# A change to a kernel

A Trainium2 kernel in Tile for eight cores. Each change is traced through the code before it is run; then its result is given, and at the end why.

## The reference

~~~python
import math
import jax, jax.numpy as jnp
from jax import lax
import numpy as np
D_MODEL = 1024
BATCH = 1
SEQ = 1024
DEPTH = 1
HEAD_DIM = 64
N_ATTN_HEADS = 8
ATTN_WIDTH = N_ATTN_HEADS * HEAD_DIM
LRU_WIDTH = D_MODEL - ATTN_WIDTH
N_LRU_BLOCKS = 8
LRU_BLOCK = LRU_WIDTH // N_LRU_BLOCKS
MIX_WIDTH = ATTN_WIDTH + LRU_WIDTH
IN_WIDTH = 3 * ATTN_WIDTH + 2 * LRU_WIDTH
CONV_WIDTH = 4
LRU_C = 8.0
D_FF = 4 * D_MODEL
BLOCK_Q = 128
EPS = 1e-6
kernel_name = 'hymba_style_rglru_stickbreaking_block'
def rms_norm(x, g):
    xf = x.astype(jnp.float32)
    y = xf * lax.rsqrt(jnp.mean(xf * xf, axis=-1, keepdims=True) + EPS)
    return (y * g.astype(jnp.float32)).astype(x.dtype)
def causal_depthwise_conv(u, w, b):
    S = u.shape[1]
    up = jnp.pad(u, ((0, 0), (CONV_WIDTH - 1, 0), (0, 0)))
    out = b
    for k in range(CONV_WIDTH):
        out = out + up[:, k:k + S] * w[k]
    return out
def _linear_rec_combine(left, right):
    a1, b1 = left
    a2, b2 = right
    return a1 * a2, a2 * b1 + b2
def rg_lru(u, w_rg, b_rg, w_ig, b_ig, lam):
    B, S, _ = u.shape
    ub = u.reshape(B, S, N_LRU_BLOCKS, LRU_BLOCK)
    r = jax.nn.sigmoid(jnp.einsum('bsnc,ncd->bsnd', ub, w_rg) + b_rg.reshape(N_LRU_BLOCKS, LRU_BLOCK))
    i = jax.nn.sigmoid(jnp.einsum('bsnc,ncd->bsnd', ub, w_ig) + b_ig.reshape(N_LRU_BLOCKS, LRU_BLOCK))
    r = r.reshape(B, S, LRU_WIDTH).astype(jnp.float32)
    i = i.reshape(B, S, LRU_WIDTH).astype(jnp.float32)
    log_a = -LRU_C * r * jax.nn.softplus(-lam.astype(jnp.float32))
    a = jnp.exp(log_a)
    mult = jnp.sqrt(-jnp.expm1(2.0 * log_a))
    bterm = mult * (i * u.astype(jnp.float32))
    _, h = lax.associative_scan(_linear_rec_combine, (a, bterm), axis=1)
    return h.astype(u.dtype)
def stick_breaking_attention(q, k, v):
    S = q.shape[1]
    scale = 1.0 / math.sqrt(HEAD_DIM)
    qf = q.astype(jnp.float32)
    kf = k.astype(jnp.float32)
    vf = v.astype(jnp.float32)
    outs = []
    for blk in range(S // BLOCK_Q):
        q0 = blk * BLOCK_Q
        end = q0 + BLOCK_Q
        z = jnp.einsum('bqhd,bkhd->bhqk', qf[:, q0:end], kf[:, :end]) * scale
        qpos = q0 + jnp.arange(BLOCK_Q)[:, None]
        kpos = jnp.arange(end)[None, :]
        mask = kpos < qpos
        log_one_minus = jnp.where(mask, jax.nn.log_sigmoid(-z), 0.0)
        suffix = lax.cumsum(log_one_minus, axis=3, reverse=True) - log_one_minus
        log_w = jax.nn.log_sigmoid(z) + suffix
        w = jnp.where(mask, jnp.exp(log_w), 0.0)
        outs.append(jnp.einsum('bhqk,bkhd->bqhd', w, vf[:, :end]))
    return jnp.concatenate(outs, axis=1).astype(v.dtype)
def hybrid_mixer(h, w_in, conv_w, conv_b, w_rg, b_rg, w_ig, b_ig, lam, q_norm_g, k_norm_g, w_out):
    B, S, _ = h.shape
    proj = h @ w_in
    q, k, v, xl, gl = jnp.split(proj, [ATTN_WIDTH, 2 * ATTN_WIDTH, 3 * ATTN_WIDTH, 3 * ATTN_WIDTH + LRU_WIDTH], axis=-1)
    q = rms_norm(q.reshape(B, S, N_ATTN_HEADS, HEAD_DIM), q_norm_g)
    k = rms_norm(k.reshape(B, S, N_ATTN_HEADS, HEAD_DIM), k_norm_g)
    v = v.reshape(B, S, N_ATTN_HEADS, HEAD_DIM)
    attn = stick_breaking_attention(q, k, v).reshape(B, S, ATTN_WIDTH)
    xl = causal_depthwise_conv(xl, conv_w, conv_b)
    lru = rg_lru(xl, w_rg, b_rg, w_ig, b_ig, lam) * jax.nn.gelu(gl)
    return jnp.concatenate([attn, lru], axis=-1) @ w_out
def sq_relu_mlp(h, w_up, w_down):
    return jnp.square(jax.nn.relu(h @ w_up)) @ w_down
def setup_float32(seed: int = 0) -> dict:
    key = jax.random.key(0)
    ks = jax.random.split(key, 17)
    f32 = jnp.float32
    nrm = lambda kk, shape, s: jax.random.normal(kk, shape, f32) * s
    a0 = jax.random.uniform(ks[10], (DEPTH, LRU_WIDTH), f32, minval=0.9, maxval=0.999)
    return {
        'x': jax.random.normal(ks[0], (BATCH, SEQ, D_MODEL), f32),
        'norm1_g': 1.0 + nrm(ks[1], (DEPTH, D_MODEL), 0.02),
        'w_in': nrm(ks[2], (DEPTH, D_MODEL, IN_WIDTH), D_MODEL ** -0.5),
        'conv_w': nrm(ks[3], (DEPTH, CONV_WIDTH, LRU_WIDTH), CONV_WIDTH ** -0.5),
        'conv_b': nrm(ks[4], (DEPTH, LRU_WIDTH), 0.01),
        'w_rg': nrm(ks[5], (DEPTH, N_LRU_BLOCKS, LRU_BLOCK, LRU_BLOCK), LRU_BLOCK ** -0.5),
        'b_rg': nrm(ks[6], (DEPTH, LRU_WIDTH), 0.01),
        'w_ig': nrm(ks[7], (DEPTH, N_LRU_BLOCKS, LRU_BLOCK, LRU_BLOCK), LRU_BLOCK ** -0.5),
        'b_ig': nrm(ks[8], (DEPTH, LRU_WIDTH), 0.01),
        'lru_lambda': jnp.log(a0) - jnp.log1p(-a0),
        'q_norm_g': 1.0 + nrm(ks[11], (DEPTH, HEAD_DIM), 0.02),
        'k_norm_g': 1.0 + nrm(ks[12], (DEPTH, HEAD_DIM), 0.02),
        'w_out': nrm(ks[13], (DEPTH, MIX_WIDTH, D_MODEL), MIX_WIDTH ** -0.5),
        'norm2_g': 1.0 + nrm(ks[14], (DEPTH, D_MODEL), 0.02),
        'w_up': nrm(ks[15], (DEPTH, D_MODEL, D_FF), D_MODEL ** -0.5),
        'w_down': nrm(ks[16], (DEPTH, D_FF, D_MODEL), D_FF ** -0.5),
    }
def reference_float32(x, norm1_g, w_in, conv_w, conv_b, w_rg, b_rg, w_ig, b_ig, lru_lambda, q_norm_g, k_norm_g, w_out, norm2_g, w_up, w_down):
    for l in range(DEPTH):
        h = rms_norm(x, norm1_g[l])
        x = x + hybrid_mixer(h, w_in[l], conv_w[l], conv_b[l], w_rg[l], b_rg[l], w_ig[l], b_ig[l],
                             lru_lambda[l], q_norm_g[l], k_norm_g[l], w_out[l])
        h = rms_norm(x, norm2_g[l])
        x = x + sq_relu_mlp(h, w_up[l], w_down[l])
    return x
_drawn_inputs = setup_float32
def setup_float32(seed=0):
    import zlib
    import numpy as np
    out = dict(_drawn_inputs(seed))
    spreads = {}
    factors = {'norm1_g': 4.154,
     'conv_b': 5.414,
     'b_rg': 33.672,
     'b_ig': 31.594,
     'q_norm_g': 8.0,
     'k_norm_g': 8.0,
     'norm2_g': 9.248}
    for name, (base, spread) in spreads.items():
        noise = np.random.default_rng([zlib.crc32(name.encode()), seed]).standard_normal(out[name].shape)
        drawn = base * np.exp(spread * noise) if base else spread * noise
        out[name] = __import__('jax').numpy.asarray(drawn.astype(out[name].dtype))
    for name, factor in factors.items():
        out[name] = (out[name] * factor).astype(out[name].dtype)
    return out
def setup_inputs():
    return {k: jnp.asarray(v).astype(jnp.bfloat16) for k, v in setup_float32(0).items()}
def reference(**inputs):
    out = reference_float32(**{k: v.astype(jnp.float32) for k, v in inputs.items()})
    return jax.tree.map(lambda v: v.astype(jnp.bfloat16), out)
~~~

## The kernel

This version passes the check below.

~~~python
from contextlib import ExitStack
import concourse.bass as bass
import concourse.tile as tile
from concourse import replica_groups as rg
from concourse import mybir
F32 = mybir.dt.float32
BF16 = mybir.dt.bfloat16
ALU = mybir.AluOpType
ACT = mybir.ActivationFunctionType
AX = mybir.AxisListType
_N_CORES = 8
EPS = 1e-6
ALL = ("core_a", "core_b", "hbm")
def input_shard_spec():
    return {
        "conv_w": (None, None, ALL),
        "conv_b": (None, ALL),
        "b_rg": (None, ALL),
        "b_ig": (None, ALL),
        "lru_lambda": (None, ALL),
        "w_rg": (None, ALL, None, None),
        "w_ig": (None, ALL, None, None),
        "w_out": (None, None, "hbm"),
        "w_up": (None, None, "hbm"),
        "w_down": (None, "hbm", None),
    }
def rev(ap):
    a = [list(d) for d in ap.ap]
    step, num = a[-1]
    a[-1] = [-step, num]
    return bass.AP(tensor=ap.tensor, offset=ap.offset + step * (num - 1), ap=a)
def kernel(tc, ins, outs):
    nc = tc.nc
    out = outs[0][0]
    x = ins["x"][0]
    w_in = ins["w_in"][0]
    w_out = ins["w_out"][0]
    w_up = ins["w_up"][0]
    w_down = ins["w_down"][0]
    V, S, G, T, Y = nc.vector, nc.scalar, nc.gpsimd, nc.tensor, nc.sync
    with ExitStack() as es:
        cst = es.enter_context(tc.sbuf_pool(name="cst", bufs=1))
        l1 = es.enter_context(tc.sbuf_pool(name="l1", bufs=1))
        wk = es.enter_context(tc.sbuf_pool(name="wk", bufs=2))
        sm = es.enter_context(tc.sbuf_pool(name="sm", bufs=2))
        ps = es.enter_context(tc.psum_pool(name="ps", bufs=2))
        pid_y = Y.partition_id()
        es.enter_context(tc.manual_schedule())
        S.preload_act_table_set("sigmoid_and_others")
        hT = [cst.tile([128, 8, 8, 64], BF16, name=f"hT{c}") for c in range(2)]
        mixr = [cst.tile([128, 8, 128], BF16, name=f"mixr{c}") for c in range(2)]
        wz = l1.tile([128, 512], BF16, tag="fin", name="wz")
        V.memset(wz[:], 0.0)
        ident = cst.tile([128, 128], BF16, name="ident")
        mask = cst.tile([128, 128], BF16, name="mask")
        G.memset(ident[:], 1.0)
        G.memset(mask[:], 0.0)
        G.affine_select(out=ident[:], in_=ident[:], pattern=[[-1, 128]], compare_op=ALU.is_equal, fill=0.0, base=0, channel_multiplier=1)
        G.affine_select(out=mask[:], in_=mask[:], pattern=[[-1, 128]], compare_op=ALU.is_gt, fill=-1e30, base=0, channel_multiplier=1)
        mhalf = cst.tile([128, 4], F32, name="mhalf")
        V.memset(mhalf[:], -0.5)
        lnb = cst.tile([128, 1], F32, name="lnb")
        V.memset(lnb[:], 1e-18)
        Ib = []
        for b in range(2):
            t = cst.tile([128, 1025], F32, name=f"I{b}")
            V.memset(t[:, 1024:1025], 1.0)
            Ib.append(t)
        X = [cst.tile([128, 259], BF16, name=f"X{c}") for c in range(2)]
        V.memset(X[0][64:128, 0:3], 0.0)
        wrg = cst.tile([128, 128], BF16, name="wrg")
        wig = cst.tile([128, 128], BF16, name="wig")
        V.memset(wrg[:], 0.0)
        V.memset(wig[:], 0.0)
        xown = l1.tile([128, 1024], BF16, tag="x2b", name="xown")
        for c in range(2):
            Y.dma_start(out=xown[c * 64:(c + 1) * 64, :], in_=x[bass.ds(pid_y * 64 + c * 512, 64), :])
        prow1 = cst.tile([8, 128], BF16, name="prow1")
        Y.dma_start(out=prow1[:], in_=ins["norm1_g"][0].rearrange("(r c) -> r c", c=128))
        win = cst.tile([128, 8, 5, 64], BF16, name="win")
        w_in_v = w_in.rearrange("(k p) c -> p k c", p=128)
        for j in (3, 4, 0, 1, 2):
            Y.dma_start(out=win[:, :, j, :], in_=w_in_v[:, :, bass.ds(pid_y * 64 + j * 512, 64)])
        def dup(ap):
            r = ap.shape[0]
            return ap.unsqueeze(1).to_broadcast([r, 2, 64])
        prow = cst.tile([18, 128], BF16, name="prow")
        def prd(a, b):
            return prow[a:b, :].rearrange("r (h c) -> r h c", h=2)
        for r, nm in ((12, "conv_b"), (13, "b_rg"), (14, "b_ig"), (15, "lru_lambda"), (16, "q_norm_g"), (17, "k_norm_g")):
            G.dma_start(out=prd(r, r + 1), in_=dup(ins[nm][:, :]))
        Y.dma_start(out=prd(8, 12), in_=dup(ins["conv_w"][0]))
        own = (pid_y % 2) * 512
        half = [own, 512 - own]
        for e in range(2):
            Y.dma_start(out=prow[4 * e:4 * e + 4, :], in_=ins["norm2_g"][0, bass.ds(half[e], 512)].rearrange("(r c) -> r c", c=128))
        for t, nm in ((wrg, "w_rg"), (wig, "w_ig")):
            for h in range(2):
                Y.dma_start(out=t[h * 64:(h + 1) * 64, h * 64:(h + 1) * 64], in_=ins[nm][0, 0])
        res = [hT[c][:].rearrange("p r k t -> p r (k t)") for c in range(2)]
        x2s = [cst.tile([128, 512], BF16, name=f"x2s{c}") for c in range(2)]
        dns = [cst.tile([128, 512], BF16, name=f"dns{c}") for c in range(2)]
        shared = [t[:] for t in hT + mixr + x2s + dns]
        cc = es.enter_context(tc.collective(replica_groups=[list(range(8))], shared_outs=shared, sems=12))
        sems = list(cc.sems)
        def warm(n, nm):
            t = ps.tile([128, 512], F32, tag="z", name=nm)
            for _ in range(n):
                T.matmul(t[:], lhsT=wz[:, 0:128], rhs=wz[:], start=True, stop=True)
        warm(8, "warm0")
        ss = cst.tile([128, 4], F32, name="ss")
        jk = [sm.tile([128, 512], BF16, tag="sq", name=f"jk{b}") for b in range(2)]
        S.activation(jk[0][:], xown[:, 0:512], ACT.Square, accum_out=ss[:, 0:1])
        V.scalar_tensor_tensor(out=jk[1][:], in0=xown[:, 512:1024], scalar=1.0, in1=xown[:, 512:1024], op0=ALU.mult, op1=ALU.mult, accum_out=ss[:, 1:2])
        V.tensor_tensor(out=ss[:, 2:3], in0=ss[:, 0:1], in1=ss[:, 1:2], op=ALU.add)
        V.tensor_scalar(out=ss[:, 2:3], in0=ss[:, 2:3], scalar1=1.0 / 1024, scalar2=EPS, op0=ALU.mult, op1=ALU.add)
        G.tensor_tensor(out=ss[:, 3:4], in0=ss[:, 2:3], in1=mhalf[:, 0:1], op=ALU.pow)
        dg = cst.tile([128, 128], BF16, name="dg")
        V.tensor_scalar(out=dg[:], in0=ident[:], scalar1=ss[:, 3:4], scalar2=None, op0=ALU.mult)
        hown = l1.tile([128, 2, 8, 64], BF16, tag="h2", name="hown")
        hps = [ps.tile([128, 4, 2, 64], F32, tag="mm", bufs=3, name=f"hps{b}") for b in range(2)]
        for k in range(8):
            T.matmul(hps[k // 4][:, k % 4].rearrange("p c t -> p (c t)"), lhsT=xown[:, k * 128:(k + 1) * 128], rhs=dg[:], start=True, stop=True)
        pp1_ps = ps.tile([128, 8], BF16, tag="ms", bufs=1, name="pp1_ps")
        T.transpose(pp1_ps[:], prow1[:], ident[0:8, 0:8])
        warm(4, "warm1")
        pp_ps = ps.tile([128, 18], BF16, tag="ms", bufs=1, name="pp_ps")
        T.transpose(pp_ps[:], prow[:], ident[0:18, 0:18])
        warm(8, "warm2")
        for c in range(2):
            V.tensor_copy(out=hown[:, c, 0:4, :], in_=hps[0][:, :, c, :])
            S.copy(hown[:, c, 4:8, :], hps[1][:, :, c, :])
            inc = cc.remote_dma_broadcast_einops(hT[c][:].rearrange("p r k t -> p r (k t)"), hown[:, c].rearrange("p k t -> p (k t)"), remote_sem=sems[c], repeat="R p f -> S p R f")
            cc.wait_inc(sems[c], inc, acquire=[hT[c][:]])
        scr3 = cst.tile([1, 4], F32, name="scr3")
        scr2 = cst.tile([1, 4], F32, name="scr2")
        scr = cst.tile([1, 8], BF16, name="scr")
        xo = [cst.tile([128, 512], BF16, name=f"xo{c}") for c in range(2)]
        wo = cst.tile([128, 8, 512], BF16, name="wo")
        wu = cst.tile([128, 8, 2048], BF16, name="wu")
        wd = cst.tile([128, 16, 1024], BF16, name="wd")
        def load_wu(n):
            for e in range(2):
                Y.dma_start(out=wu[:, 4 * e:4 * e + 4, n * 512:(n + 1) * 512], in_=w_up[bass.ds(half[e], 512), n * 512:(n + 1) * 512].rearrange("(k p) f -> p k f", p=128))
        def load_wd(e, q):
            Y.dma_start(out=wd[:, 8 * q:8 * q + 8, e * 512:(e + 1) * 512], in_=w_down[q * 1024:(q + 1) * 1024, bass.ds(half[e], 512)].rearrange("(m p) d -> p m d", p=128))
        def late_weights():
            Y.dma_start(out=scr2[:], in_=live["st", 1, 0][0:1, 0, :])
            load_wu(3)
        def last_weights():
            Y.dma_start(out=scr3[:], in_=live["x2", 0][0:1, 0:4])
            for e in (1, 0):
                for q in range(2):
                    load_wd(e, q)
        pp1 = cst.tile([128, 8], F32, name="pp1")
        V.tensor_copy(out=pp1[:], in_=pp1_ps[:])
        for k in range(8):
            V.tensor_scalar(out=win[:, k], in0=win[:, k], scalar1=pp1[:, k:k + 1], scalar2=None, op0=ALU.mult)
        pp = cst.tile([128, 18], F32, name="pp")
        V.tensor_copy(out=pp[:], in_=pp_ps[:])
        gqk = cst.tile([128, 1], F32, name="gqk")
        bh = cst.tile([128, 2], F32, name="bh")
        dcv = cst.tile([128, 4, 128], BF16, name="dcv")
        sp2 = cst.tile([128, 1], F32, name="sp2")
        nsp4 = cst.tile([128, 1], F32, name="nsp4")
        def params():
            V.tensor_tensor(out=gqk[:], in0=pp[:, 16:17], in1=pp[:, 17:18], op=ALU.mult)
            V.tensor_scalar(out=bh[:], in0=pp[:, 13:15], scalar1=0.5, scalar2=None, op0=ALU.mult)
            for k in range(4):
                V.tensor_scalar(out=dcv[:, k, :], in0=ident[:], scalar1=pp[:, 8 + k:9 + k], scalar2=None, op0=ALU.mult)
            S.activation(sp2[:], pp[:, 15:16], ACT.Softplus, scale=-1.0)
            S.preload_act_table_set("sigmoid_and_others")
            V.tensor_scalar(out=sp2[:], in0=sp2[:], scalar1=2.0, scalar2=None, op0=ALU.mult)
            V.tensor_scalar(out=nsp4[:], in0=sp2[:], scalar1=-2.0, scalar2=None, op0=ALU.mult)
        vt = cst.tile([128, 8, 64], BF16, name="vt")
        qT = cst.tile([64, 1024], BF16, name="qT")
        kT = cst.tile([64, 1024], BF16, name="kT")
        mix = [cst.tile([128, 4, 2, 128], BF16, name=f"mix{c}") for c in range(2)]
        gls = [cst.tile([128, 256], BF16, name=f"gl{c}") for c in range(2)]
        carry = cst.tile([128, 4], F32, name="carry")
        live = {}
        def hr(c, *hs):
            for h in hs:
                t = wk.tile([128, 8, 4, 64], BF16, tag="hr", name=f"hr{c}{h}")
                V.tensor_copy(out=t[:], in_=hT[c][:, 4 * h:4 * h + 4].rearrange("p r k t -> p k r t"))
                live["hr", c, h] = t
        def xg_mm(c, k0=0, k1=8):
            if k0 == 0:
                live["xg", c] = ps.tile([128, 512], F32, tag="mm", bufs=3, name=f"xg{c}")
            xg = live["xg", c]
            for k in range(k0, k1):
                T.matmul(xg[:], lhsT=win[:, k, 3:5, :].rearrange("p j c -> p (j c)"), rhs=hT[c][:, :, k, :], start=(k == 0), stop=(k == 7))
        def xg_ev(c):
            Xc, xg = X[c], live["xg", c]
            V.tensor_copy(out=Xc[0:64, 0:259], in_=xg[0:64, 253:512])
            if c == 0:
                V.tensor_copy(out=X[1][64:128, 0:3], in_=xg[0:64, 509:512])
        def xg_ev2(c):
            Xc, xg = X[c], live["xg", c]
            S.copy(Xc[64:128, 3:259], xg[0:64, 0:256])
            S.copy(gls[c][0:64, :], xg[64:128, 256:512])
            S.copy(gls[c][64:128, :], xg[64:128, 0:256])
        def qkv_mm(c, h, *tiles):
            i = 4 * c + 2 * h
            t = live["hr", c, h]
            if ("pj", c, h) not in live:
                live["pj", c, h] = ps.tile([128, 2, 256], F32, tag="mm", bufs=3, name=f"pj{i}")
            pj = live["pj", c, h]
            for a in tiles or range(2):
                for k in range(8):
                    T.matmul(pj[:, a, 0:192], lhsT=t[:, k, 2 * a:2 * a + 2, :].rearrange("p r t -> p (r t)"), rhs=win[:, k, 0:3, :].rearrange("p j c -> p (j c)"), start=(k == 0), stop=(k == 7))
        def qkv_sq(c, h):
            i = 4 * c + 2 * h
            pj = live["pj", c, h]
            sq = sm.tile([128, 2, 128], F32, tag="sq", name=f"sq{i}")
            S.activation(sq[:], pj[:, :, 0:128], ACT.Square)
            live["sq", c, h] = sq
        def qkv_v(c, h):
            i = 4 * c + 2 * h
            S.copy(vt[:, i:i + 2, :], live["pj", c, h][:, :, 128:192])
        def qkv_st(c, h):
            i = 4 * c + 2 * h
            st = sm.tile([128, 2, 4], F32, tag="st", name=f"st{i}")
            V.tensor_reduce(out=st[:, 0, :], in_=live["sq", c, h][:].rearrange("p a (j b) -> p (a j) b", j=2), axis=AX.X, op=ALU.add)
            V.tensor_scalar(out=st[:, 0, :], in0=st[:, 0, :], scalar1=64.0 * EPS, scalar2=None, op0=ALU.add)
            live["st", c, h] = st
        def qkv_pow(c, h):
            st = live["st", c, h]
            G.tensor_tensor(out=st[:, 1, :], in0=st[:, 0, :], in1=mhalf[:], op=ALU.pow)
        def qk_n(c, h):
            i = 4 * c + 2 * h
            pj, st = live["pj", c, h], live["st", c, h]
            qk = sm.tile([128, 2, 2, 64], BF16, tag="qk", name=f"qk{i}")
            V.tensor_tensor(out=qk[:], in0=pj[:, :, 0:128].rearrange("p a (j b) -> p a j b", j=2), in1=st[:, 1, :].rearrange("p (a j) -> p a j", a=2).unsqueeze(3).to_broadcast([128, 2, 2, 64]), op=ALU.mult)
            live["qk", c, h] = qk
        def qk_t(c, h):
            i = 4 * c + 2 * h
            qk = live["qk", c, h]
            qkT = ps.tile([128, 2, 128], BF16, tag="ms", bufs=1, name=f"qkT{i}")
            live["qkT", c, h] = qkT
            for a in range(2):
                T.transpose(qkT[:, a, :], qk[:, a].rearrange("p j b -> p (j b)"), ident[:])
            V.tensor_scalar(out=qT[:, i * 128:(i + 2) * 128], in0=qkT[0:64].rearrange("p a t -> p (a t)"), scalar1=gqk[0:64, :], scalar2=None, op0=ALU.mult)
        def k_ev(c, h):
            i = 4 * c + 2 * h
            qkT = live["qkT", c, h]
            S.copy(kT[:, i * 128:(i + 2) * 128], qkT[64:128].rearrange("p a t -> p (a t)"))
        def Z(i):
            n = (i + 1) * 128
            s = wk.tile([128, 1024], F32, tag="s", name=f"s{i}")
            for k0 in range(0, n, 512):
                m = min(512, n - k0)
                z = ps.tile([128, 512], F32, tag="z", name=f"z{i}_{k0}")
                last = k0 + m == n
                T.matmul(z[:, 0:m], lhsT=qT[:, i * 128:(i + 1) * 128], rhs=kT[:, k0:k0 + m], start=True, stop=not last)
                if last:
                    T.matmul(z[:, m - 128:m], lhsT=ident[:], rhs=mask[:], start=False, stop=True)
                live["z", i, k0] = z
            live["s", i] = s
        def SG(i):
            n = (i + 1) * 128
            for k0 in range(0, n, 512):
                m = min(512, n - k0)
                S.activation(live["s", i][:, k0:k0 + m], live["z", i, k0][:, 0:m], ACT.Sigmoid, scale=-8.0)
        def SC(i):
            n = (i + 1) * 128
            o = 1024 - n
            I = Ib[i % 2]
            sr = rev(live["s", i][:, 0:n])
            V.tensor_tensor_scan(out=rev(I[:, o:1024]), data0=sr, data1=sr, initial=1.0, op0=ALU.mult, op1=ALU.min)
            w = wk.tile([128, 1024], BF16, tag="w", name=f"w{i}")
            G.tensor_tensor(out=w[:, 0:n], in0=I[:, o + 1:1025], in1=I[:, o:1024], op=ALU.subtract)
            live["w", i] = w
        def W(i):
            w = live["w", i]
            tp = ps.tile([128, 8, 128], BF16, tag="tp", name=f"wtp{i}")
            for k in range(i + 1):
                T.transpose(tp[:, k, :], w[:, k * 128:(k + 1) * 128], ident[:])
            live["wtp", i] = tp
        def WE(i, eng=None):
            tp = live["wtp", i]
            wT = wk.tile([128, 8, 128], BF16, tag="wT", name=f"wT{i}")
            if eng is V:
                V.tensor_copy(out=wT[:, 0:i + 1], in_=tp[:, 0:i + 1])
            else:
                S.copy(wT[:, 0:i + 1], tp[:, 0:i + 1])
            live["wT", i] = wT
        def PV(i):
            c, wT = i // 4, live["wT", i]
            po = ps.tile([64, 128], F32, tag="ms", bufs=1, name=f"po{i}")
            for k in range(i + 1):
                T.matmul(po[:], lhsT=vt[:, k, :], rhs=wT[:, k, :], start=(k == 0), stop=(k == i))
            live["po", i] = po
        def MX(i):
            c, po = i // 4, live["po", i]
            S.copy(mix[c][0:64, i % 4, :, :], po[:].unsqueeze(1).to_broadcast([64, 2, 128]))
        def lt(nm, c, dt=F32):
            t = l1.tile([128, 256], dt, tag=nm, name=f"{nm}{c}")
            live[nm, c] = t
            return t
        def lru_u(c):
            gl, Xc = gls[c][:], X[c]
            u_ps = ps.tile([128, 256], F32, tag="z", name=f"u_ps{c}")
            for k in range(4):
                T.matmul(u_ps[:], lhsT=dcv[:, k, :], rhs=Xc[:, k:k + 256], start=(k == 0), stop=(k == 3))
            u = lt("u", c, BF16)
            S.activation(u[:], u_ps[:], ACT.Identity, bias=pp[:, 12:13])
        def lru_g2(c):
            gl = gls[c][:]
            g2 = lt("g2", c)
            S.activation(g2[:], gl, ACT.Square, scale=0.044715 ** 0.5)
            V.scalar_tensor_tensor(out=g2[:], in0=g2[:], scalar=1.0, in1=gl, op0=ALU.add, op1=ALU.mult)
        def lru_g(c):
            u = live["u", c]
            ri = ps.tile([128, 2, 256], F32, tag="z", name=f"ri{c}")
            T.matmul(ri[:, 0, :], lhsT=wrg[:], rhs=u[:], start=True, stop=True)
            T.matmul(ri[:, 1, :], lhsT=wig[:], rhs=u[:], start=True, stop=True)
            live["ri", c] = ri
        def lru_r(c):
            ri = live["ri", c]
            S.activation(lt("tr", c)[:], ri[:, 0, :], ACT.Tanh, bias=bh[:, 0:1], scale=0.5)
            S.activation(lt("ti", c)[:], ri[:, 1, :], ACT.Tanh, bias=bh[:, 1:2], scale=0.5)
        def lru_t(c):
            S.activation(lt("th", c)[:], live["tr", c][:], ACT.Tanh, bias=sp2[:], scale=sp2[:])
        def lru_tg(c):
            tg = lt("tg", c)
            S.activation(tg[:], live["g2", c][:], ACT.Tanh, scale=(2.0 / 3.141592653589793) ** 0.5)
        def lru_v(c):
            b = lt("b", c)
            V.scalar_tensor_tensor(out=b[:], in0=live["ti", c][:], scalar=1.0, in1=live["u", c][:], op0=ALU.add, op1=ALU.mult)
        def lru_vg(c):
            tg = live["tg", c]
            V.scalar_tensor_tensor(out=tg[:], in0=tg[:], scalar=1.0, in1=gls[c][:], op0=ALU.add, op1=ALU.mult)
        def lru_e(c):
            th, l1t, l2t, a, sq = live["th", c], lt("l1t", c), lt("l2t", c), lt("a", c), lt("sqt", c)
            S.preload_act_table_set("natural_log_exp_and_others")
            S.activation(l1t[:], th[:], ACT.Ln, bias=lnb[:])
            S.activation(l2t[:], th[:], ACT.Ln, bias=1.0)
            S.activation(a[:], live["tr", c][:], ACT.Exp, scale=nsp4[:], bias=nsp4[:])
        def lru_e2(c):
            l1t, l2t = live["l1t", c], live["l2t", c]
            V.scalar_tensor_tensor(out=l1t[:], in0=l1t[:], scalar=0.5, in1=l2t[:], op0=ALU.mult, op1=ALU.subtract)
        def lru_f(c):
            S.activation(live["sqt", c][:], live["l1t", c][:], ACT.Exp)
        def tanh_set():
            S.preload_act_table_set("sigmoid_and_others")
        def lru_h(c):
            a, b, sq, tg = live["a", c], live["b", c], live["sqt", c], live["tg", c]
            V.scalar_tensor_tensor(out=b[:], in0=b[:], scalar=0.5, in1=sq[:], op0=ALU.mult, op1=ALU.mult)
            h = lt("h", c)
            init = 0.0 if c == 0 else carry[64:128, 1:2]
            V.tensor_tensor_scan(out=h[64:128, :], data0=a[64:128, :], data1=b[64:128, :], initial=init, op0=ALU.mult, op1=ALU.add)
            V.tensor_copy(out=carry[0:64, 0:1], in_=h[64:128, 255:256])
            for q in range(2):
                sl = slice(64 * (1 - q), 64 * (1 - q) + 64)
                if q == 1:
                    V.tensor_tensor_scan(out=h[sl, :], data0=a[sl, :], data1=b[sl, :], initial=carry[0:64, 0:1], op0=ALU.mult, op1=ALU.add)
                    if c == 0:
                        V.tensor_copy(out=carry[64:128, 1:2], in_=h[0:64, 255:256])
                for e in range(2):
                    (G if q == 0 else V).tensor_tensor(out=mix[c][64:128, 2 * q:2 * q + 2, e, :], in0=h[sl, :].rearrange("p (a b) -> p a b", a=2), in1=tg[sl, :].rearrange("p (a b) -> p a b", a=2), op=ALU.mult)
        def send(peer, sem, dst, src, acquire):
            for arm in tc.SwitchCoreId(engines=(mybir.EngineType.Pool,), n=128):
                r = arm.logical % 8
                phys = [rg.logical_to_physical_core_id(arm.logical - r + q) for q in range(8)]
                mask = lambda q: rg.get_dma_mask_from_physical(phys[q], phys[peer(q)])
                pa = rg.PhysicalAddress.from_phys(phys[peer(r)])
                cc.remote_dma(dst(r), src, remote_sem=sem, pid=pa.pnc, routing_id=pa.rid, dma_engine_mask=mask(r))
                n = sum(bin(mask(q)).count("1") for q in range(8) if peer(q) == r)
                if n:
                    cc.wait_inc(sem, n, acquire=[acquire])
        def sibling(r):
            return r ^ 1
        def a2a(c):
            inc = cc.remote_dma_broadcast_einops(mixr[c][:], mix[c][:].rearrange("p a b t -> p (a b t)"), remote_sem=sems[2 + c], rearrange="R p (S t) -> S p R t")
            cc.wait_inc(sems[2 + c], inc, acquire=[mixr[c][:]])
        def y_mm(c):
            y = ps.tile([128, 512], F32, tag="mm", bufs=3, name=f"y{c}")
            T.matmul(y[:], lhsT=ident[:], rhs=xo[c][:], start=True, stop=False)
            for k in range(8):
                T.matmul(y[:], lhsT=mixr[c][:, k, :], rhs=wo[:, k, :], start=False, stop=(k == 7))
            live["y", c] = y
            live["x2", c] = wk.tile([128, 512], F32, tag="hr", name=f"x2{c}")
            live["x2b", c] = l1.tile([128, 512], BF16, tag="x2b", name=f"x2b{c}")
            live["h2", c] = l1.tile([128, 8, 128], BF16, tag="h2", name=f"h2{c}")
            live["s2", c] = sm.tile([128, 4], F32, tag="s2", name=f"s2{c}")
        def y_b(c):
            S.copy(live["x2b", c][:], live["y", c][:])
        def y_send(c):
            send(sibling, sems[4 + c], lambda r: x2s[c][:], live["x2b", c][:], x2s[c][:])
        def y_x(c):
            S.copy(live["x2", c][:], live["y", c][:])
        def y_sq(c, e):
            jk = sm.tile([128, 512], BF16, tag="sq", name=f"jk{c}{e}")
            S.activation(jk[:], (x2s[c] if e else live["x2", c])[:], ACT.Square, accum_out=live["s2", c][:, e:e + 1])
        def y_t(c, e):
            tp = live["htp", c, e] = ps.tile([128, 4, 128], BF16, tag="tp", name=f"htp{c}{e}")
            src = x2s[c] if e else live["x2b", c]
            for k in range(4):
                T.transpose(tp[:, k, :], src[:, k * 128:(k + 1) * 128], ident[:])
        def y_h(c, e):
            V.tensor_tensor(out=live["h2", c][:, 4 * e:4 * e + 4, :], in0=live["htp", c, e][:], in1=pp[:, 4 * e:4 * e + 4].unsqueeze(2).to_broadcast([128, 4, 128]), op=ALU.mult)
        def up_mm(c, n):
            h2 = live["h2", c]
            if n == 0:
                live["actT", c] = l1.tile([128, 16, 128], BF16, tag="actT", name=f"actT{c}")
            up = ps.tile([128, 4, 128], F32, tag="mm", bufs=3, name=f"up{c}{n}")
            for j in range(4):
                m = 4 * n + j
                for k in range(8):
                    T.matmul(up[:, j, :], lhsT=wu[:, k, m * 128:(m + 1) * 128], rhs=h2[:, k, :], start=(k == 0), stop=(k == 7))
            live["up", c, n] = up
        def up_ev(c, n):
            ru = wk.tile([128, 4, 128], BF16, tag="ru", name=f"ru{c}{n}")
            S.activation(ru[:], live["up", c, n][:], ACT.Relu)
            live["ru", c, n] = ru
        def up_a(c, n):
            ru = live["ru", c, n]
            V.tensor_tensor(out=live["actT", c][:, 4 * n:4 * n + 4, :], in0=ru[:], in1=ru[:], op=ALU.mult)
        def r2_v(c):
            s2 = live["s2", c]
            r2 = sm.tile([128, 2], F32, tag="r2", name=f"r2{c}")
            V.tensor_tensor(out=r2[:, 0:1], in0=s2[:, 0:1], in1=s2[:, 1:2], op=ALU.add)
            V.tensor_scalar(out=r2[:, 0:1], in0=r2[:, 0:1], scalar1=1.0 / 1024, scalar2=EPS, op0=ALU.mult, op1=ALU.add)
            V.reciprocal(out=r2[:, 1:2], in_=r2[:, 0:1])
            live["r2", c] = r2
        def dn_mm(c, e, c0=0, c1=512, m0=0, m1=16):
            if (c, e, c0) not in live:
                live[c, e, c0] = ps.tile([128, c1 - c0], F32, tag="mm", bufs=3, name=f"dn{c}{e}{c0}")
            for m in range(m0, m1):
                T.matmul(live[c, e, c0][:], lhsT=live["actT", c][:, m, :], rhs=wd[:, m, e * 512 + c0:e * 512 + c1], start=(m == 0), stop=(m == 15))
        def dn_sib(c):
            po = wk.tile([128, 512], BF16, tag="po", name=f"po{c}")
            V.tensor_scalar(out=po[:], in0=live[c, 1, 0][:], scalar1=live["r2", c][:, 1:2], scalar2=None, op0=ALU.mult)
            send(sibling, sems[6 + c], lambda r: dns[c][:], po[:], dns[c][:])
        def dn_pre(c):
            x2 = live["x2", c]
            V.tensor_tensor(out=x2[:], in0=x2[:], in1=dns[c][:], op=ALU.add)
        def dn_own(c, c0=0, c1=512):
            fo = wk.tile([128, c1 - c0], BF16, tag="fo", name=f"fo{c}{c0}")
            V.scalar_tensor_tensor(out=fo[:], in0=live[c, 0, c0][:], scalar=live["r2", c][:, 1:2], in1=live["x2", c][:, c0:c1], op0=ALU.mult, op1=ALU.add)
            part = res[c].rearrange("p r f -> p (r f)")[:, 8 * c0:8 * c1].rearrange("p (r f) -> p r f", r=8)
            send(lambda r: 0, sems[8 + 2 * c + (c0 > 0)], lambda r: part[:, r], fo[:], part)
            live["part", c, c0] = part
        def store(c, c0=0, c1=512):
            part = live["part", c, c0].rearrange("p (a b) f -> p a b f", b=2)
            for b in range(2):
                (S if b else Y).dma_start(out=out[c * 512:(c + 1) * 512, b * 512 + c0:b * 512 + c1].rearrange("(a p) f -> p a f", p=128), in_=part[:, :, b])
        hr(0, 0, 1)
        Y.dma_start(out=scr[0:1, 0:1], in_=live["hr", 0, 0][0:1, 0, 0, 0:1])
        for c in range(2):
            Y.dma_start(out=xo[c][:], in_=x[bass.ds((pid_y // 2) * 128 + c * 512, 128), bass.ds(own, 512)])
        for h in range(2):
            Y.dma_start(out=wo[h * 64:(h + 1) * 64], in_=w_out[h * 512:(h + 1) * 512, :].rearrange("(k p) d -> p k d", p=64))
        for n in range(3):
            load_wu(n)
        xg_mm(0)
        params()
        xg_ev(0)
        xg_ev2(0)
        qkv_mm(0, 0)
        qkv_sq(0, 0)
        qkv_st(0, 0)
        qkv_pow(0, 0)
        qkv_v(0, 0)
        lru_u(0)
        qkv_mm(0, 1)
        hr(1, 0, 1)
        lru_g(0)
        qkv_sq(0, 1)
        lru_r(0)
        xg_mm(1, 0, 4)
        qkv_st(0, 1)
        qkv_pow(0, 1)
        qk_n(0, 0)
        qk_t(0, 0)
        k_ev(0, 0)
        qkv_v(0, 1)
        xg_mm(1, 4, 8)
        Z(0)
        Z(1)
        SG(0)
        SG(1)
        qk_n(0, 1)
        qk_t(0, 1)
        k_ev(0, 1)
        SC(0)
        qkv_mm(1, 0, 0)
        lru_t(0)
        SC(1)
        Z(2)
        Z(3)
        SG(2)
        lru_g2(0)
        SG(3)
        lru_tg(0)
        lru_v(0)
        qkv_mm(1, 0, 1)
        SC(2)
        W(0)
        lru_e(0)
        SC(3)
        W(1)
        WE(0, V)
        WE(1, V)
        qkv_mm(1, 1, 0)
        W(2)
        lru_e2(0)
        WE(2)
        PV(0)
        PV(1)
        qkv_mm(1, 1, 1)
        W(3)
        lru_f(0)
        MX(0)
        MX(1)
        PV(2)
        WE(3)
        lru_vg(0)
        xg_ev(1)
        lru_h(0)
        MX(2)
        PV(3)
        MX(3)
        a2a(0)
        warm(6, "warm3")
        qkv_sq(1, 0)
        qkv_sq(1, 1)
        qkv_st(1, 0)
        late_weights()
        qkv_pow(1, 0)
        qkv_st(1, 1)
        qkv_pow(1, 1)
        xg_ev2(1)
        qkv_v(1, 0)
        qkv_v(1, 1)
        lru_u(1)
        warm(3, "warm4")
        tanh_set()
        qk_n(1, 0)
        qk_n(1, 1)
        y_mm(0)
        y_b(0)
        y_send(0)
        qk_t(1, 0)
        k_ev(1, 0)
        lru_g(1)
        qk_t(1, 1)
        k_ev(1, 1)
        y_x(0)
        last_weights()
        y_t(0, 0)
        y_h(0, 0)
        lru_r(1)
        Z(4)
        SG(4)
        SC(4)
        y_t(0, 1)
        Z(5)
        y_h(0, 1)
        SG(5)
        SC(5)
        lru_t(1)
        up_mm(0, 0)
        lru_g2(1)
        lru_tg(1)
        Z(6)
        up_ev(0, 0)
        SG(6)
        W(4)
        SC(6)
        up_a(0, 0)
        WE(4)
        up_mm(0, 1)
        Z(7)
        up_ev(0, 1)
        SG(7)
        lru_v(1)
        SC(7)
        W(5)
        PV(4)
        lru_e(1)
        up_mm(0, 2)
        up_a(0, 1)
        WE(5)
        lru_e2(1)
        MX(4)
        lru_f(1)
        up_ev(0, 2)
        lru_vg(1)
        lru_h(1)
        up_a(0, 2)
        W(6)
        PV(5)
        up_mm(0, 3)
        WE(6)
        MX(5)
        up_ev(0, 3)
        up_a(0, 3)
        W(7)
        PV(6)
        WE(7)
        MX(6)
        y_sq(0, 0)
        y_sq(0, 1)
        r2_v(0)
        dn_mm(0, 1, m1=8)
        PV(7)
        MX(7)
        a2a(1)
        dn_mm(0, 1, m0=8)
        dn_sib(0)
        y_mm(1)
        y_b(1)
        y_send(1)
        y_x(1)
        dn_mm(0, 0, m1=8)
        y_t(1, 0)
        y_h(1, 0)
        dn_pre(0)
        dn_mm(0, 0, m0=8)
        y_t(1, 1)
        y_h(1, 1)
        dn_own(0)
        up_mm(1, 0)
        up_ev(1, 0)
        up_a(1, 0)
        store(0)
        y_sq(1, 0)
        y_sq(1, 1)
        up_mm(1, 1)
        up_ev(1, 1)
        up_a(1, 1)
        r2_v(1)
        up_mm(1, 2)
        up_ev(1, 2)
        up_a(1, 2)
        up_mm(1, 3)
        up_ev(1, 3)
        up_a(1, 3)
        dn_mm(1, 1)
        dn_sib(1)
        dn_mm(1, 0, 0, 256)
        dn_mm(1, 0, 256, 512)
        dn_pre(1)
        dn_own(1, 0, 256)
        dn_own(1, 256, 512)
        store(1, 0, 256)
        store(1, 256, 512)
~~~

## The check

Each version is built for the chip and then run in the instruction-level simulator with its race detector on. The run must end, and the outputs must be finite and agree with the reference within bounds. A version can fail by a data race, a semaphore race, a deadlock, NaN or inf, wrong values, a read of memory that it has not written, or a refusal by the build. The simulator fills memory that was never written with NaN and refuses most reads of bytes that still belong to an earlier tile. Tile gives a tile its slot at its first write; tiles of one tag take their slots in the order in which the code first writes them, while other ready work may be reordered; a deadlock over slots is found when the kernel is built. The race detector takes semaphore waits and drains, with what follows from them, as order. Queue order serves between TensorE's matmuls and transposes, except in the row-tile case below; on another engine it does not order a compute instruction's write after an earlier compute instruction's read, whatever the distance. It also counts as data races, when nothing orders them, two engines on one PSUM bank and 32-partition quadrant, reads included; two matmuls from different row tiles of one tiling mode into one bank and quadrant; and two Pool instructions in which different Q7 cores both read or both write the same 16 partitions, the cores being counted from each operand's start partition. A wait on an engine's compute instruction covers its earlier compute instructions. Most reads of SBUF or PSUM bytes last written under another tensor's name are refused, padding included.

## Change 1, to the kernel above

~~~diff
--- before.py
+++ after.py
@@ -286,14 +286,14 @@
                 S.copy(wT[:, 0:i + 1], tp[:, 0:i + 1])
             live["wT", i] = wT
         def PV(i):
-            c, wT = i // 4, live["wT", i]
-            po = ps.tile([64, 128], F32, tag="ms", bufs=1, name=f"po{i}")
+            wT, j = live["wT", i], i % 2
+            if j == 0:
+                live["po", i // 2] = ps.tile([64, 2, 128], F32, tag="ms", bufs=1, name=f"po{i}")
+            po = live["po", i // 2]
             for k in range(i + 1):
-                T.matmul(po[:], lhsT=vt[:, k, :], rhs=wT[:, k, :], start=(k == 0), stop=(k == i))
-            live["po", i] = po
-        def MX(i):
-            c, po = i // 4, live["po", i]
-            S.copy(mix[c][0:64, i % 4, :, :], po[:].unsqueeze(1).to_broadcast([64, 2, 128]))
+                T.matmul(po[:, j, :], lhsT=vt[:, k, :], rhs=wT[:, k, :], start=(k == 0), stop=(k == i))
+        def MX(g):
+            S.copy(mix[g // 2][0:64, 2 * (g % 2):2 * (g % 2) + 2, :, :], live["po", g][:].unsqueeze(2).to_broadcast([64, 2, 2, 128]))
         def lt(nm, c, dt=F32):
             t = l1.tile([128, 256], dt, tag=nm, name=f"{nm}{c}")
             live[nm, c] = t
@@ -309,6 +309,8 @@
             gl = gls[c][:]
             g2 = lt("g2", c)
             S.activation(g2[:], gl, ACT.Square, scale=0.044715 ** 0.5)
+        def lru_g2v(c):
+            gl, g2 = gls[c][:], live["g2", c]
             V.scalar_tensor_tensor(out=g2[:], in0=g2[:], scalar=1.0, in1=gl, op0=ALU.add, op1=ALU.mult)
         def lru_g(c):
             u = live["u", c]
@@ -400,16 +402,17 @@
                 T.transpose(tp[:, k, :], src[:, k * 128:(k + 1) * 128], ident[:])
         def y_h(c, e):
             V.tensor_tensor(out=live["h2", c][:, 4 * e:4 * e + 4, :], in0=live["htp", c, e][:], in1=pp[:, 4 * e:4 * e + 4].unsqueeze(2).to_broadcast([128, 4, 128]), op=ALU.mult)
-        def up_mm(c, n):
+        def up_mm(c, n, *es):
             h2 = live["h2", c]
-            if n == 0:
+            if ("actT", c) not in live:
                 live["actT", c] = l1.tile([128, 16, 128], BF16, tag="actT", name=f"actT{c}")
-            up = ps.tile([128, 4, 128], F32, tag="mm", bufs=3, name=f"up{c}{n}")
-            for j in range(4):
+            if ("up", c, n) not in live:
+                live["up", c, n] = ps.tile([128, 4, 128], F32, tag="mm", bufs=3, name=f"up{c}{n}")
+            up = live["up", c, n]
+            for e, j in ([(0, 0)] if es == (0,) else [(1, 0)] + [(None, j) for j in range(1, 4)] if es else [(None, j) for j in range(4)]):
                 m = 4 * n + j
-                for k in range(8):
+                for k in range(8) if e is None else range(4 * e, 4 * e + 4):
                     T.matmul(up[:, j, :], lhsT=wu[:, k, m * 128:(m + 1) * 128], rhs=h2[:, k, :], start=(k == 0), stop=(k == 7))
-            live["up", c, n] = up
         def up_ev(c, n):
             ru = wk.tile([128, 4, 128], BF16, tag="ru", name=f"ru{c}{n}")
             S.activation(ru[:], live["up", c, n][:], ACT.Relu)
@@ -465,35 +468,37 @@
         qkv_v(0, 0)
         lru_u(0)
         qkv_mm(0, 1)
-        hr(1, 0, 1)
+        hr(1, 0)
         lru_g(0)
         qkv_sq(0, 1)
         lru_r(0)
+        qk_n(0, 0)
+        qk_t(0, 0)
         xg_mm(1, 0, 4)
         qkv_st(0, 1)
         qkv_pow(0, 1)
-        qk_n(0, 0)
-        qk_t(0, 0)
         k_ev(0, 0)
         qkv_v(0, 1)
-        xg_mm(1, 4, 8)
+        lru_t(0)
         Z(0)
         Z(1)
         SG(0)
         SG(1)
+        lru_g2(0)
+        xg_mm(1, 4, 8)
+        hr(1, 1)
         qk_n(0, 1)
+        lru_g2v(0)
+        SC(0)
         qk_t(0, 1)
         k_ev(0, 1)
-        SC(0)
+        SC(1)
         qkv_mm(1, 0, 0)
-        lru_t(0)
-        SC(1)
+        lru_tg(0)
         Z(2)
         Z(3)
         SG(2)
-        lru_g2(0)
         SG(3)
-        lru_tg(0)
         lru_v(0)
         qkv_mm(1, 0, 1)
         SC(2)
@@ -504,28 +509,27 @@
         WE(0, V)
         WE(1, V)
         qkv_mm(1, 1, 0)
+        PV(0)
+        PV(1)
         W(2)
         lru_e2(0)
-        WE(2)
-        PV(0)
-        PV(1)
-        qkv_mm(1, 1, 1)
-        W(3)
+        WE(2, V)
         lru_f(0)
         MX(0)
-        MX(1)
+        W(3)
         PV(2)
         WE(3)
+        qkv_sq(1, 0)
         lru_vg(0)
         xg_ev(1)
         lru_h(0)
-        MX(2)
         PV(3)
-        MX(3)
+        qkv_mm(1, 1, 1)
+        MX(1)
         a2a(0)
+        qkv_sq(1, 1)
         warm(6, "warm3")
-        qkv_sq(1, 0)
-        qkv_sq(1, 1)
+        tanh_set()
         qkv_st(1, 0)
         late_weights()
         qkv_pow(1, 0)
@@ -535,102 +539,106 @@
         qkv_v(1, 0)
         qkv_v(1, 1)
         lru_u(1)
-        warm(3, "warm4")
-        tanh_set()
         qk_n(1, 0)
-        qk_n(1, 1)
-        y_mm(0)
-        y_b(0)
-        y_send(0)
         qk_t(1, 0)
         k_ev(1, 0)
         lru_g(1)
+        lru_r(1)
+        qk_n(1, 1)
+        warm(2, "warm4")
+        y_mm(0)
         qk_t(1, 1)
+        y_b(0)
+        y_send(0)
         k_ev(1, 1)
+        Z(4)
+        SG(4)
+        y_t(0, 0)
+        y_h(0, 0)
         y_x(0)
         last_weights()
-        y_t(0, 0)
-        y_h(0, 0)
-        lru_r(1)
-        Z(4)
-        SG(4)
+        up_mm(0, 0, 0)
+        Z(5)
+        SG(5)
         SC(4)
+        up_mm(0, 1, 0)
         y_t(0, 1)
-        Z(5)
         y_h(0, 1)
-        SG(5)
         SC(5)
         lru_t(1)
-        up_mm(0, 0)
+        up_mm(0, 0, 1)
         lru_g2(1)
+        lru_g2v(1)
         lru_tg(1)
+        up_ev(0, 0)
+        up_mm(0, 1, 1)
         Z(6)
-        up_ev(0, 0)
         SG(6)
+        up_ev(0, 1)
         W(4)
         SC(6)
         up_a(0, 0)
         WE(4)
-        up_mm(0, 1)
+        up_mm(0, 2)
         Z(7)
-        up_ev(0, 1)
         SG(7)
         lru_v(1)
         SC(7)
         W(5)
         PV(4)
         lru_e(1)
-        up_mm(0, 2)
         up_a(0, 1)
         WE(5)
+        lru_vg(1)
         lru_e2(1)
-        MX(4)
         lru_f(1)
         up_ev(0, 2)
-        lru_vg(1)
+        up_mm(0, 3)
         lru_h(1)
         up_a(0, 2)
         W(6)
         PV(5)
-        up_mm(0, 3)
         WE(6)
-        MX(5)
+        MX(2)
         up_ev(0, 3)
-        up_a(0, 3)
-        W(7)
-        PV(6)
-        WE(7)
-        MX(6)
         y_sq(0, 0)
         y_sq(0, 1)
         r2_v(0)
         dn_mm(0, 1, m1=8)
+        W(7)
+        PV(6)
+        WE(7)
+        up_a(0, 3)
+        dn_mm(0, 1, m0=8, m1=12)
         PV(7)
-        MX(7)
+        MX(3)
         a2a(1)
-        dn_mm(0, 1, m0=8)
+        dn_mm(0, 1, m0=12)
         dn_sib(0)
+        dn_mm(0, 0, m1=4)
         y_mm(1)
         y_b(1)
         y_send(1)
         y_x(1)
-        dn_mm(0, 0, m1=8)
+        dn_mm(0, 0, m0=4, m1=8)
         y_t(1, 0)
         y_h(1, 0)
         dn_pre(0)
         dn_mm(0, 0, m0=8)
         y_t(1, 1)
+        dn_own(0)
+        up_mm(1, 0, 0)
         y_h(1, 1)
-        dn_own(0)
-        up_mm(1, 0)
+        up_mm(1, 1, 0)
+        up_mm(1, 0, 1)
         up_ev(1, 0)
         up_a(1, 0)
+        y_sq(1, 0)
         store(0)
-        y_sq(1, 0)
-        y_sq(1, 1)
-        up_mm(1, 1)
+        up_mm(1, 1, 1)
         up_ev(1, 1)
         up_a(1, 1)
+        y_sq(1, 1)
         r2_v(1)
         up_mm(1, 2)
         up_ev(1, 2)
~~~

### Trace

1. Hunks in order.
 - PV/MX: one PSUM tile `[64, 2, 128]` F32 (tag "ms", bufs=1) per pair of blocks. `MX(g)` copies a pair into `mix`.
 - lru_g2 is split into `lru_g2` (ScalarE) and `lru_g2v` (VectorE), tile "g2".
 - up_mm gains `*es`: column block j=0 of an "mm" tile can be accumulated in two calls, and tiles are made when first absent from `live`.
 - Schedule, first hunk: `hr(1, 0, 1)` is split, qk_n/qk_t(0,0), lru_t(0) and lru_tg(0) move, and the second half of `xg_mm(1)` comes after SG(1).
 - Schedule, second hunk: PV(0)/PV(1) come before W(2), `WE(2, V)`, four single MX become MX(0) and MX(1), `qkv_mm(1, 1, 1)` is later, qkv_sq(1,*) and tanh_set are earlier.
 - Schedule, third hunk: warm4 is shorter and after lru_g(1); split up_mm calls; up_a(0,3), the dn_mm splits, dn_own(0), y_sq(1,*) and store(0) move.

2. MX indices. g=0: i=0,1, `mix[0][0:64, 0:2]`. g=1: i=2,3, `mix[0][0:64, 2:4]`. g=2: `mix[1][0:64, 0:2]`. g=3: `mix[1][0:64, 2:4]`. Input `[64,2,128]`, unsqueezed at 2 and broadcast, is `[64,2,2,128]`, so each block goes to both e copies as before. One partition dim plus three free dims fits the 4-D operand that the Trainium skill describes for engine instructions. The new call list holds MX(0) after PV(1), MX(1) after PV(3), MX(2) after PV(5), MX(3) after PV(7), with no old MX(4..7) left.

3. Does PV(1)'s `start=(k == 0)` destroy block 0? The pair takes 1024 bytes of one bank. The Trainium skill (PSUM) says first_mm clears the bits of the bank, not its data. PV(0) has issued `stop` and nothing adds to `po[:, 0]` again; PV(1)'s k=1 finds its own bit set. PV(6), PV(7) are the same with 7 and 8 steps. Data stays.

4. "ms" with one slot, in first-write order: pp1_ps, pp_ps, qkT0, qkT2, po0, po2, qkT4, qkT6, po4, po6. k_ev(0,0) precedes qk_t(0,1); k_ev(0,1) precedes PV(0); MX(0) precedes PV(2); MX(1) precedes qk_t(1,0); k_ev(1,0) precedes qk_t(1,1); k_ev(1,1) precedes PV(4); MX(2) precedes PV(6). Every release is earlier in the text than the next first write, so no cycle.

5. up_mm. `es=()`: four j, k 0..7. `es=(0,)`: only (0,0), k 0..3, start at k=0, no stop. `es=(1,)`: (1,0), k 4..7, start never, stop at 7; then j=1..3 in full. Can another start clear the half-open j=0 group? Between `up_mm(0, 0, 0)` and `up_mm(0, 0, 1)` TensorE writes z5, up01 and htp01, all other live tiles and so other banks. j=1's start comes after j=0's k=7. For c=1, `up_mm(1, 0, 0)`, `up_mm(1, 1, 0)`, `up_mm(1, 0, 1)`, `up_mm(1, 1, 1)` behave alike. Values hold.

6. Are h2 rows written before they are read? k 0..3 come from y_h(c,0), before both `es=(0,)` calls. k 4..7 come from y_h(0,1), before `up_mm(0, 0, 1)`; for c=1 y_h(1,1) stands before `up_mm(1, 0, 1)`. The remaining n=2,3 calls are later.

7. "mm" with three slots: hps0, hps1, xg0, pj00, pj01, xg1, pj10, pj11, y0, up00, up01, up02, up03, dn01, dn00, y1, up10, up11, up12, up13, dn11, dn10 halves. The tight ones:
 - pj11 needs pj01 free: qkv_sq, qkv_v and qk_n(0,1) are earlier.
 - y0 needs xg1 free: `xg_ev(1)` and `xg_ev2(1)` are earlier.
 - up01 needs pj11 free: qk_n(1,1) is earlier.
 - up02 needs y0 free: y_b(0), y_x(0) are earlier.
 - up03 needs up00 free: up_ev(0,0) is earlier.
 - up11 needs a free slot: y_b(1), y_x(1) are earlier, and dn_own(0) now stands before `up_mm(1, 0, 0)`.
 Had dn_own stayed lower this could have stuck; it did not.

8. Other PSUM tags. "z": ri1 is read by lru_r(1), now before Z(4); u_ps1 by lru_u(1) before warm4, and warm4 has no reader. "tp": W(2) needs WE(0), W(3) WE(1), y_t(0,0) WE(2), W(4) y_h(0,0), W(7) WE(5). All are earlier.

9. SBUF tags. "hr": hr10 follows qkv_mm(0,0); hr11 follows qkv_mm(0,1) and precedes `qkv_mm(1, 1, 0)`; x2 of c=0 follows qkv_mm(1,0,1). "wT": wT2 needs PV(0), wT3 PV(1), wT6 PV(4), wT7 PV(5): all earlier. "w": w2 is first written in SC(2), before W(0) in the text. Question: a cycle? Pool waits on W(0), which TensorE reaches after qkv_mm(1,0,1); that needs hr10 and a pj slot, both from VectorE and ScalarE work ahead of SC(2). w0 was made by Pool earlier. No cycle. "ru": up_ev(0,1) now precedes up_a(0,0), two live in two slots; up_ev(0,2) follows up_a(0,0).

10. Same-engine reuse, since queue order does not cover write after read. "tr": ScalarE reads tr0 in lru_t(0), lru_e(0); lru_r(1) writes it after waiting for ri1, whose matmul waited on ScalarE's lru_u(1), covering the earlier reads. "st": VectorE reads st(0,1) in qk_n(0,1); qkv_st(1,1) waits on ScalarE, whose k_ev(0,1) waited on the transposes of that qk. "b": lru_v(1) follows SC(4) on VectorE, which waits through z4 on qk_t(1,1)'s VectorE output, issued after lru_h(0). These close.

11. Tables. lru_t(0), lru_g2(0), lru_tg(0) and SG(0..3) all precede lru_e(0)'s load. tanh_set follows lru_f(0)'s Exp; only copies, squares and identity stand between, and the Trainium skill calls the cheap functions filler in every set. lru_r(1), SG(4..7), lru_t(1), lru_tg(1) lie between tanh_set and lru_e(1). Correct sets.

12. lru split: lru_g2v(0) comes after lru_g2(0) and before lru_tg(0); lru_g2v(1) likewise. lru_vg(1) follows lru_tg(1) and precedes lru_h(1).

13. MLP down. `dn_mm(0, 1, m1=8)` needs actT 0..7 (up_a(0,0), up_a(0,1)); m 8..11 needs up_a(0,2); m 12..15 needs up_a(0,3), placed before. dn00's groups m 0..3, 4..7, 8..15 keep start at 0 and stop at 15. y_sq(0,0) reads x2 before dn_pre(0) adds dns; y_sq(1,0) before dn_pre(1). r2_v(1) follows both y_sq(1,*).

14. Remote traffic. Pool's order a2a(0), y_send(0), a2a(1), dn_sib(0), y_send(1), dn_own(0), dn_sib(1) is unchanged, as are semaphores and counts. ScalarE's half of `store(0)` waits for all cores' dn_own(0), none of which needs ScalarE work after store(0). Peers overwrite core 0's hT[1] only after its a2a(1), which depends on the later hr(1,1) read through qkv, PV and mix. No new crossing.

15. Weighing: no fault was found. The riskiest new access is the half-finished j=0 group of `up_mm(0, 0, 0)`, left open while other work runs; it is closed by `[(1, 0)] + [(None, j) for j in range(1, 4)]`, which completes j=0 before any other start in that bank. The paired po tile is next, closed by MX after the second PV. A pass is forecast.

Verdict before the run: it passes the check (chance of passing: 88 in 100).

### Result

The version passed the check.

## Why change 1 passed

A near version gave wrong values:

~~~text
AssertionError: relative error 5.390136e-01 > 2e-2
assert 0.539013608134988 < 0.02
~~~

From that version to this one:

~~~diff
--- before.py
+++ after.py
@@ -489,4 +489,5 @@
         hr(1, 1)
         qk_n(0, 1)
+        lru_g2v(0)
         SC(0)
         qk_t(0, 1)
@@ -499,5 +500,4 @@
         SG(2)
         SG(3)
-        lru_g2v(0)
         lru_v(0)
         qkv_mm(1, 0, 1)
~~~

The change could most easily have broken at the split of `lru_g2`. ScalarE now writes only the scaled square; VectorE's `lru_g2v` must turn it into (g2 + 1)·gl before `lru_tg` takes its tanh. `lru_g2` writes the tile `live["g2", c]`, `lru_g2v` rewrites it in place and `lru_tg` reads it, so the text order selects which contents the read gets.

In the passing version `lru_g2v(0)` follows `qk_n(0, 1)`, ahead of `lru_tg(0)`. In the near version it follows `SG(3)`, after `lru_tg(0)`. The tanh then receives 0.044715·gl² without the added 1 and the factor gl. The late VectorE write is finite and nothing later reads it; Tile orders it behind the read, so neither a race nor an unwritten read arises. The gelu gate for c=0 is wrong, and `lru_h(0)` multiplies it into `mix[0]`.

The near run's message, relative error 5.390136e-01 against 2e-2, fits; the two versions differ only in that line's place. For c=1, `lru_g2v(1)` stands directly between `lru_g2(1)` and `lru_tg(1)`.

The rule comes from the code and from Tile's tracking of dependencies in traced order. The simulator pass settles nothing about the chip: not run there.

The trace in hindsight. Step 12 decided it: `lru_g2v(0)` before `lru_tg(0)`. Step 15 ranked other accesses riskiest.

False, step 4: "Every release is earlier in the text than the next first write". `V.tensor_copy(out=pp1[:], in_=pp1_ps[:])` stands after the transpose that first writes `pp_ps` in the one "ms" slot. That pair is unchanged, and VectorE reaches the copy without needing `pp_ps`, so there is still no cycle.

False, step 7: "Had dn_own stayed lower this could have stuck". The old place, just after `y_h(1, 1)`, still precedes `up_mm(1, 1, 0)`, where up11 is first written.

False, step 10: "waits through z4 on qk_t(1,1)'s VectorE output". `Z(4)` reads qT columns 512 to 639, written by `qk_t(1, 0)`; that also follows `lru_h(0)`, so the point still closes.

False, step 11: "only copies, squares and identity stand between". `lru_u(1)`'s Identity comes after `tanh_set()`.

The pass settles the doubt over slot deadlock at the build, and the one over open groups in the simulator only.

To carry over. When an in-place two-engine helper is split, check in the text that the second half still precedes every reader of the tile: Tile follows traced order, so a late second half gives wrong values without a race.
